# A change to a kernel

A Trainium2 kernel in Tile for eight cores. Each change is traced through the code before it is run; then its result is given, and at the end why.

## The inputs

From the reference program:

~~~python
D_MODEL = 1024
BATCH = 1
SEQ = 256
DEPTH = 1
DEC_BATCH = 1
DEC_SEQ = 2048
PAST_LEN = 128
D_MIX = D_MODEL
N_MIXERS = 4
D_BRANCH = D_MIX // N_MIXERS
N_GROUPS = 4
D_GROUP = D_BRANCH // N_GROUPS
POOL_WINDOWS = (2, 4, 8, 16)
CHUNK = 128
GRID_W = 64
NA_KH_MAX = 8
NA_KW = 16
N_IN_SLICES = 11
D_IN = N_IN_SLICES * D_BRANCH
RMS_EPS = 1e-6
LN_EPS = 1e-5
kernel_name = "hybrid_parallel_group_encoder"
_first_inputs = setup_float32
_narrow_inputs = setup_float32
_drawn_inputs = setup_float32
def setup_float32(seed: int = 0) -> dict:
    key = jax.random.key(0)
    ks = jax.random.split(key, 17)
    f32 = jnp.float32
    n = lambda k, s: jax.random.normal(k, s, f32)
    return {
        "x_prompt": n(ks[0], (BATCH, SEQ, D_MODEL)),
        "x_sample": n(ks[1], (DEC_BATCH, DEC_SEQ, D_MODEL)),
        "c_prompt": n(ks[2], (BATCH, D_MODEL)),
        "c_sample": n(ks[3], (DEC_BATCH, D_MODEL)),
        "norm_g": 1.0 + 0.02 * n(ks[4], (DEPTH, D_MODEL)),
        "w_ada": n(ks[5], (DEPTH, D_MODEL, 3 * D_MODEL)) * (0.5 * D_MODEL ** -0.5),
        "b_ada": 0.02 * n(ks[6], (DEPTH, 3 * D_MODEL)),
        "w_in": n(ks[7], (DEPTH, D_MODEL, D_IN)) * D_MODEL ** -0.5,
        "w_out": n(ks[8], (DEPTH, D_MIX, D_MODEL)) * D_MIX ** -0.5,
        "pool_w": n(ks[9], (DEPTH, N_GROUPS, D_GROUP, D_GROUP)) * D_GROUP ** -0.5,
        "pool_scale": 1.0 + 0.02 * n(ks[10], (DEPTH, D_BRANCH)),
        "sgu_norm_g": 1.0 + 0.02 * n(ks[11], (DEPTH, D_BRANCH)),
        "sgu_w": n(ks[12], (DEPTH, N_GROUPS, CHUNK, CHUNK)) * CHUNK ** -0.5,
        "sgu_b": 1.0 + 0.02 * n(ks[13], (DEPTH, N_GROUPS, CHUNK)),
        "fnet_w": n(ks[14], (DEPTH, N_GROUPS, D_GROUP, D_GROUP)) * D_GROUP ** -0.5,
        "na_rpb": 0.1 * n(ks[15], (DEPTH, N_GROUPS, 2 * NA_KH_MAX - 1, 2 * NA_KW - 1)),
        "final_norm_g": 1.0 + 0.02 * n(ks[16], (D_MODEL,)),
    }
def setup_float32(seed=0):
    import zlib
    import numpy as np
    out = dict(_first_inputs(seed))
    spreads = {}
    factors = {'norm_g': 8.0,
     'b_ada': 4.513,
     'pool_scale': 8.0,
     'sgu_norm_g': 8.0,
     'sgu_b': 8.0,
     'na_rpb': 8.0,
     'final_norm_g': 2.864}
    for name, (base, spread) in spreads.items():
        noise = np.random.default_rng([zlib.crc32(name.encode()), seed]).standard_normal(out[name].shape)
        drawn = base * np.exp(spread * noise) if base else spread * noise
        out[name] = __import__('jax').numpy.asarray(drawn.astype(out[name].dtype))
    for name, factor in factors.items():
        out[name] = (out[name] * factor).astype(out[name].dtype)
    return out
def setup_float32(seed=0):
    out = dict(_narrow_inputs(seed))
    wider = {'pool_scale': 4.62,
     'sgu_norm_g': 6.08,
     'sgu_b': 6.27,
     'na_rpb': 7.51,
     'final_norm_g': 3.37}
    for name, times in wider.items():
        mean = out[name].mean()
        out[name] = (mean + times * (out[name] - mean)).astype(out[name].dtype)
    return out
def setup_float32(seed=0):
    import zlib
    import numpy as np
    out = dict(_drawn_inputs(seed))
    spreads = {}
    factors = {}
    for name, (base, spread) in spreads.items():
        noise = np.random.default_rng([zlib.crc32(name.encode()), seed]).standard_normal(out[name].shape)
        drawn = base * np.exp(spread * noise) if base else spread * noise
        out[name] = __import__('jax').numpy.asarray(drawn.astype(out[name].dtype))
    for name, factor in factors.items():
        out[name] = (out[name] * factor).astype(out[name].dtype)
    return out
def setup_inputs():
    return {k: jnp.asarray(v).astype(jnp.bfloat16) for k, v in setup_float32(0).items()}
~~~

## The kernel

This version passes the check below.

~~~python
import numpy as np
import ml_dtypes
from concourse import mybir
import concourse.bass as bass
from concourse.libnrt import PhysicalAddress, get_dma_mask_from_physical, logical_to_physical_core_id
BF = mybir.dt.bfloat16
F32 = mybir.dt.float32
AF = mybir.ActivationFunctionType
ALU = mybir.AluOpType
AX = ("core_a", "core_b", "hbm")
G8 = [list(range(8))]
NEG = -1.0e30
def input_shard_spec():
    return {"w_ada": (None, None, AX), "b_ada": (None, AX)}
def _bf(a):
    return np.ascontiguousarray(np.asarray(a, dtype=np.float64).astype(np.float32)).astype(ml_dtypes.bfloat16)
def _tables():
    t = {}
    t["ident"] = _bf(np.eye(128))
    p = np.arange(128)[:, None, None]
    lt = np.arange(8)[None, :, None]
    l = lt * 128 + p
    par, m = np.meshgrid(np.arange(2), np.arange(128), indexing="ij")
    ct = np.zeros((8, 128, 8, 2, 256))
    for i in range(8):
        k = (256 * i + 2 * m + par).reshape(-1)[None, None, :]
        ang = 2 * np.pi * ((l * k) % 2048) / 2048
        ct[i, :, :, 0] = np.cos(ang)
        ct[i, :, :, 1] = np.sin(ang)
    t["dft"] = _bf(ct)
    pt = np.zeros((8, 128, 2, 2, 32))
    l2 = np.arange(2)[None, :, None] * 128 + np.arange(128)[:, None, None]
    for i in range(8):
        k = (32 * i + np.arange(32))[None, None, :]
        ang = 2 * np.pi * ((l2 * k) % 256) / 256
        pt[i, :, :, 0] = np.cos(ang)
        pt[i, :, :, 1] = np.sin(ang)
    c = np.arange(64)
    C = np.cos(2 * np.pi * np.outer(c, c) / 64)
    Sn = -np.sin(2 * np.pi * np.outer(c, c) / 64)
    bd = np.zeros((128, 2, 128))
    for h in range(2):
        bd[64 * h:64 * h + 64, 0, 64 * h:64 * h + 64] = C
        bd[64 * h:64 * h + 64, 1, 64 * h:64 * h + 64] = Sn
    hm = np.ones((8, 128, 32))
    hm[0, :, 0:8] = 0
    hm[7, :, 8:16] = 0
    hm[0, :, 16:24] = 0
    hm[7, :, 24:32] = 0
    ic = np.zeros((8, 128, 2, 288))
    for i in range(8):
        for g, w in enumerate((2, 4, 8, 16)):
            for L, n, o in ((2048, 256, 0), (256, 32, 256)):
                tt = n * i + np.arange(n)
                lo = np.clip(tt - w // 2, 0, L)
                hi = np.clip(tt - w // 2 + w, 0, L)
                ic[i, 64 * (g % 2):64 * (g % 2) + 64, g // 2, o:o + n] = 1.0 / (hi - lo)
    cm = np.zeros((128, 2, 40))
    for half in range(2):
        cc = 32 * half + 31 - np.arange(32)
        cst = np.clip(cc - 8, 0, 48)
        kc = np.arange(64)
        ok = (kc[None] >= cst[:, None]) & (kc[None] < cst[:, None] + 16)
        mm = np.where(ok, 0.0, NEG)
        cm[:, half] = np.tile(mm[:, (0 if half == 0 else 24):(40 if half == 0 else 64)], (4, 1))
    sel = np.zeros((8, 128, 4))
    sel[:, :, 1] = 1
    sel[:, :, 3] = 1
    sel[0, :, 0], sel[0, :, 1] = 1, 0
    sel[7, :, 2], sel[7, :, 3] = 1, 0
    rep = lambda a: np.broadcast_to(a.reshape(1, 128, -1), (8, 128, a.size // 128))
    t["blob"] = _bf(np.concatenate([hm, sel, rep(cm), rep(bd), ic.reshape(8, 128, -1), pt.reshape(8, 128, -1)], axis=2))
    return t
def kernel(tc, ins, outs):
    nc = tc.nc
    T = {k: nc.inline_tensor(v, name="tab_" + k) for k, v in _tables().items()}
    POOLE = [mybir.EngineType.Pool]
    def popc(m):
        return bin(m).count("1")
    def phys(arm, rank):
        base = arm.logical - arm.logical % 8
        return PhysicalAddress.from_phys(
            logical_to_physical_core_id(base + rank, arm.pa.node_id, trn_type="TRN2"), arm.pa.node_id)
    def send(cc, arm, d, dst, src, sem, local=None):
        t = phys(arm, d)
        m = get_dma_mask_from_physical(arm.pa.phys, t.phys)
        cc.remote_dma(dst, src, remote_sem=sem, pid=t.pnc, routing_id=t.rid, dma_engine_mask=m, local_sem=local)
        return popc(m)
    def expect(arm, plan):
        r = arm.logical % 8
        return sum(popc(get_dma_mask_from_physical(phys(arm, s).phys, arm.pa.phys))
                   for s in range(8) for e in plan(s) if e[0] == r)
    import contextlib
    es = contextlib.ExitStack()
    with es:
        es.enter_context(tc.manual_schedule())
        sb = es.enter_context(tc.sbuf_pool(name="sb", bufs=1))
        wk = es.enter_context(tc.sbuf_pool(name="wk", bufs=2))
        ps = es.enter_context(tc.psum_pool(name="ps", bufs=8))
        def S(name, shape, dt=BF):
            return sb.tile(shape, dt, name=name)
        def P(shape, dt=F32, name="pb"):
            return ps.tile(shape, dt, name=name, tag="bank")
        xe = S("xe", [128, 2, 8, 256])
        wada = xe[:].rearrange("p a b c -> p (a b c)")[:, 0:3072].rearrange("p (k c) -> p k c", k=8)
        cvec = S("cvec", [128, 2, 8])
        xt = S("xt", [128, 3, 1024])
        bada = S("bada", [1, 384])
        wsrc = ins["w_ada"][0].rearrange("(p k) c -> p k c", k=8)
        ident = S("ident", [128, 128])
        rows = S("rows", [12, 128])
        ones = S("ones", [1, 2])
        ssq = S("ssq", [128, 3], F32)
        mhalf = S("mhalf", [128, 1], F32)
        zz = S("zz", [1, 128])
        dmy = S("dmy", [1, 2])
        cth = S("cth", [128, 2, 8])
        csil = S("csil", [128, 2, 8])
        bdw = S("bdw", [128, 2, 2, 128])
        qbd = S("qbd", [128, 2, 9, 4, 32])
        pbias = S("pbias", [128, 4, 64])
        pbufs = [S("pb%d" % i, [128, 8, 64]) for i in range(4)]
        for tl, v in [(ones, 1.0), (mhalf, -0.5), (ssq, 1.0), (zz, 0.0), (qbd, 0.0), (bdw, 0.0), (pbias, NEG)] + [(pb, 0.0) for pb in pbufs]:
            nc.vector.memset(tl[:], v)
        nc.sync.dma_start(out=ident[:], in_=T["ident"][:, :])
        for h in range(2):
            nc.sync.dma_start(out=wada[:, 4 * h:4 * h + 4], in_=wsrc[:, 4 * h:4 * h + 4])
        nc.gpsimd.dma_start(out=cvec[:, 0, :], in_=ins["c_sample"][0].rearrange("(p k) -> p k", k=8))
        nc.gpsimd.dma_start(out=cvec[:, 1, :], in_=ins["c_prompt"][0].rearrange("(p k) -> p k", k=8))
        pidA = nc.scalar.partition_id()
        for t in range(2):
            nc.scalar.dma_start(out=xt[:, t, :], in_=ins["x_sample"][0, bass.ds(pidA * 256 + 128 * t, 128), :])
        nc.scalar.dma_start(out=xt[0:32, 2, :], in_=ins["x_prompt"][0, bass.ds(pidA * 32, 32), :])
        nc.scalar.dma_start(out=xt[32:40, 2, :], in_=ins["x_prompt"][0, bass.ds((pidA * 32 + 248) % 256, 8), :])
        pidP = nc.gpsimd.partition_id()
        nc.gpsimd.dma_start(out=xt[40:48, 2, :], in_=ins["x_prompt"][0, bass.ds((pidP * 32 + 32) % 256, 8), :])
        nc.gpsimd.dma_start(out=xt[48:56, 2, :], in_=ins["x_sample"][0, bass.ds((pidP * 256 + 2040) % 2048, 8), :])
        nc.gpsimd.dma_start(out=xt[56:64, 2, :], in_=ins["x_sample"][0, bass.ds((pidP * 256 + 256) % 2048, 8), :])
        nc.scalar.activation(out=dmy[:], in_=ones[:], func=AF.Gelu_apprx_tanh)
        nc.scalar.activation(out=cth[:], in_=cvec[:], func=AF.Tanh, scale=0.5)
        nc.vector.scalar_tensor_tensor(out=csil[:], in0=cth[:], scalar=1.0, in1=cvec[:], op0=ALU.add, op1=ALU.mult)
        nc.vector.tensor_scalar(out=csil[:], in0=csil[:], scalar1=0.5, scalar2=None, op0=ALU.mult)
        nc.sync.dma_start(out=bada[:], in_=ins["b_ada"][:, :])
        nc.sync.dma_start(out=rows[0:8], in_=ins["norm_g"][0].rearrange("(k p) -> k p", p=128))
        winb = S("winb", [128, 4, 8, 256])
        A_IN, A_G, B_U, B_V, B_G, C_IN, C_G, D_Q, D_K, D_V, D_G = range(11)
        ORDER = (D_V, D_K, C_IN, B_V, D_Q, A_IN, B_U, D_G, B_G, A_G, C_G)
        win = {s: winb[:, i % 4] for i, s in enumerate(ORDER)}
        def load_win(s):
            nc.sync.dma_start(out=win[s], in_=ins["w_in"][0][:, s * 256:(s + 1) * 256].rearrange("(k p) c -> p k c", p=128))
        load_win(D_V)
        nc.sync.dma_start(out=rows[8:10], in_=ins["pool_scale"][0].rearrange("(k p) -> k p", p=128))
        nc.sync.dma_start(out=rows[10:12], in_=ins["sgu_norm_g"][0].rearrange("(k p) -> k p", p=128))
        scr = nc.dram_tensor("rpb_scr", [1, 2048], BF)
        nc.gpsimd.dma_start(out=scr[0:1, 64:1924], in_=ins["na_rpb"].rearrange("o h a b -> o (h a b)"))
        pad = scr[0:1, 0:1]
        nc.gpsimd.dma_start(out=bass.AP(tensor=pad.tensor, offset=pad.offset, ap=[[2048, 1], [1924, 2], [1, 64]]), in_=zz[0:1, :].rearrange("o (a b) -> o a b", a=2))
        blob = S("blob", [128, 1076])
        pidS = nc.sync.partition_id()
        nc.sync.dma_start(out=blob[:], in_=T["blob"][bass.ds(pidS, 1)].rearrange("o p c -> (o p) c"))
        hmask = blob[:, 0:32]
        cmask = blob[:, 36:116].rearrange("p (h c) -> p h c", h=2)
        cs64 = blob[:, 116:372].rearrange("p (f c) -> p f c", f=2)
        icnt = blob[:, 372:948].rearrange("p (a c) -> p a c", a=2)
        dftp = blob[:, 948:1076].rearrange("p (l f c) -> p l f c", l=2, f=2)
        sel = S("sel", [128, 4], F32)
        btab = S("btab", [128, 2, 15, 40])
        rtab = S("rtab", [128, 15, 48])
        mod_s = S("mod_s", [128, 3, 2], F32)
        modl = S("modl", [128, 8, 6], F32)
        landx = S("landx", [128, 8, 512])
        vE = S("vE", [128, 6, 256])
        kT = [S("kT%d" % ct, [128, 12, 64]) for ct in range(2)]
        landkp = S("landkp", [128, 8, 64])
        landpp = S("landpp", [128, 2, 768])
        kp = S("kp", [128, 2, 32])
        gx = S("gx", [128, 2, 256])
        pp = S("pp", [32, 3, 256])
        halo = [ap for tl in (kT[0], kT[1]) for ap in (tl[:, 0:4, :], tl[:, 8:12, :])] + [vE[:, 0:2, :], vE[:, 4:6, :]]
        def plan_m(r):
            return [((r + j) % 8, modl[:, r, :], mod_s[:].rearrange("p t i -> p (t i)")) for j in range(8)]
        def plan_kv(r):
            out = []
            for d in range(8):
                prv = d - 1 if d else 1
                nxt = d + 1 if d < 7 else 6
                for src_rank, s0 in ((prv, 0), (nxt, 8)):
                    if src_rank == r:
                        for ct in range(2):
                            out.append((d, kT[ct][:, s0:s0 + 4, :], kT[ct][:, 4:8, :]))
                        out.append((d, vE[:, s0 // 2:s0 // 2 + 2, :], vE[:, 2:4, :]))
            for j in range(8):
                out.append(((r + j) % 8, landkp[:, r, :], kp[:].rearrange("p a b -> p (a b)")))
            return out
        def plan_x(r):
            return [((r + j) % 8, landx[:, r, :], gx[:].rearrange("p t c -> p (t c)")) for j in range(8)]
        def plan_p(r):
            return [((r + j) % 8, landpp[32 * (r % 4):32 * (r % 4) + 32, r // 4, :], pp[:].rearrange("p a b -> p (a b)")) for j in range(8)]
        ces = es.enter_context(contextlib.ExitStack())
        coll = ces.enter_context(tc.collective(replica_groups=G8, shared_outs=[modl[:], landx[:], landkp[:], landpp[:]] + halo, sems=5))
        def exchange(plan, sem, acq):
            for arm in tc.SwitchCoreId(POOLE, n=128):
                r = arm.logical % 8
                sent[arm.logical] = sent.get(arm.logical, 0) + sum(send(coll, arm, d, dst, src, sem, coll.sems[4]) for d, dst, src in plan(r))
                coll.wait_inc(sem, expect(arm, plan), acquire=acq)
        mps = P([128, 3, 2])
        for t in range(3):
            for k in range(8):
                nc.tensor.matmul(mps[:, t, :], wada[:, k, t * 128:(t + 1) * 128], csil[:, :, k], start=(k == 0), stop=False)
            nc.tensor.matmul(mps[:, t, :], bada[0:1, t * 128:(t + 1) * 128], ones[:], start=False, stop=True)
        junk = S("junk", [128, 1024])
        junk2 = S("junk2", [128, 1024])
        rstd = S("rstd", [128, 3], F32)
        xn = S("xn", [128, 3, 1024])
        NTOK = (128, 128, 64)
        cps = P([128, 16], BF)
        nc.tensor.transpose(cps[:, 0:8], rows[0:8], ident[0:8, 0:8])
        cols = S("cols", [128, 16], F32)
        def f_rstd(a, b):
            nc.vector.tensor_scalar(out=rstd[:, a:b], in0=ssq[:, a:b], scalar1=1.0 / 1024, scalar2=1e-6, op0=ALU.mult, op1=ALU.add)
            nc.gpsimd.tensor_tensor(out=rstd[:, a:b], in0=rstd[:, a:b], in1=mhalf[:].broadcast_to([128, b - a]), op=ALU.pow)
        def f_xn(t):
            n = NTOK[t]
            nc.vector.tensor_scalar(out=xn[0:n, t], in0=xt[0:n, t], scalar1=rstd[0:n, t:t + 1], scalar2=None, op0=ALU.mult)
        nc.scalar.activation(out=junk[:], in_=xt[:, 1], func=AF.Square, accum_out=ssq[:, 1:2])
        nc.vector.tensor_tensor_reduce(out=junk2[:], in0=xt[:, 0], in1=xt[:, 0], scale=1.0, scalar=0.0, op0=ALU.mult, op1=ALU.add, accum_out=ssq[:, 0:1])
        nc.scalar.activation(out=junk[0:64], in_=xt[0:64, 2], func=AF.Square, accum_out=ssq[0:64, 2:3])
        f_rstd(0, 1)
        nc.vector.tensor_copy(out=mod_s[:], in_=mps[:])
        for s in ORDER[1:4]:
            nc.vector.tensor_copy(out=win[s][0:1, 0, 0:1], in_=mod_s[0:1, 2, 0:1])
            load_win(s)
        sent = {}
        exchange(plan_m, coll.sems[0], [modl[:]])
        modv = modl[:].rearrange("p r (t i) -> p (r t) i", i=2)
        tpA = [P([128, 4, 256], BF), P([128, 4, 256], BF)]
        tpB = P([128, 8, 64], BF)
        f_xn(0)
        nc.vector.tensor_copy(out=cols[:, 0:8], in_=cps[:, 0:8])
        f_rstd(1, 3)
        f_xn(1)
        f_xn(2)
        for t in range(3):
            n = NTOK[t]
            for k in range(8):
                dst = tpA[k // 4][:, k % 4, t * 128:(t + 1) * 128] if t < 2 else tpB[:, k, :]
                nc.tensor.transpose(dst, xn[0:n, t, k * 128:(k + 1) * 128], ident[0:n, 0:n])
        for h in range(4):
            src = scr[0:1, 0:1]
            src = bass.AP(tensor=src.tensor, offset=src.offset + 64 - 24 + 465 * h, ap=[[1, 32], [31, 15], [1, 48]])
            nc.scalar.dma_start(out=rtab[32 * h:32 * h + 32], in_=src)
        amul = S("amul", [128, 8, 2], F32)
        nc.vector.scalar_tensor_tensor(out=amul[:], in0=modv[:, 8:16, :], scalar=1.0,
                                       in1=cols[:, 0:8].rearrange("p (k o) -> p k o", o=1).broadcast_to([128, 8, 2]),
                                       op0=ALU.add, op1=ALU.mult)
        hT = S("hT", [128, 8, 320])
        sguw = S("sguw", [128, 4, 128])
        nc.sync.dma_start(out=sguw[:], in_=ins["sgu_w"][0].rearrange("h p q -> p h q"))
        for which, nm in ((0, "pool_w"), (1, "fnet_w")):
            for h in range(2):
                nc.sync.dma_start(out=bdw[64 * h:64 * h + 64, which, :, 64 * h:64 * h + 64],
                                  in_=ins[nm][0].rearrange("(ct h) c d -> h c ct d", h=2)[h])
        bB = S("bB", [128, 2, 128])
        for h in range(2):
            srcb = ins["sgu_b"][0, h:h + 1, :]
            nc.sync.dma_start(out=bB[64 * h:64 * h + 64], in_=bass.AP(tensor=srcb.tensor, offset=srcb.offset, ap=[[0, 64], [256, 2], [1, 128]]))
        for k in range(8):
            src = tpA[k // 4][:, k % 4, :]
            if k < 4:
                nc.vector.tensor_scalar(out=hT[:, k, 0:256], in0=src, scalar1=amul[:, k, 0:1], scalar2=modv[:, k, 0:1], op0=ALU.mult, op1=ALU.add)
            else:
                nc.scalar.activation(out=hT[:, k, 0:256], in_=src, func=AF.Identity, scale=amul[:, k, 0:1], bias=modv[:, k, 0:1])
        for lo, hi, idx in ((256, 304, 1), (304, 320, 0)):
            n = hi - lo
            nc.vector.tensor_tensor(out=hT[:, :, lo:hi], in0=tpB[:, :, lo - 256:hi - 256], in1=amul[:, :, idx:idx + 1].broadcast_to([128, 8, n]), op=ALU.mult)
            nc.vector.tensor_tensor(out=hT[:, :, lo:hi], in0=hT[:, :, lo:hi], in1=modv[:, 0:8, idx:idx + 1].broadcast_to([128, 8, n]), op=ALU.add)
        gb = S("gb", [128, 8, 2])
        nc.vector.tensor_scalar(out=gb[:], in0=modv[:, 16:24, :], scalar1=0.5, scalar2=None, op0=ALU.mult)
        for half in range(2):
            nc.gpsimd.tensor_tensor(out=btab[:, half], in0=rtab[:, :, 8 - 8 * half:48 - 8 * half], in1=cmask[:, half:half + 1, :].broadcast_to([128, 15, 40]), op=ALU.add)
        bias = S("bias", [128, 4, 2, 8, 40])
        for a in range(4):
            nc.gpsimd.tensor_copy(out=bias[:, a], in_=btab[:, :, 3:11, :])
        nc.gpsimd.tensor_copy(out=pbias[:, :, bass.ds((pidP % 2) * 24, 40)], in_=btab[:, bass.ds(pidP % 2, 1), bass.ds(7 - pidP // 2, 4), :].rearrange("p o r c -> p (o r) c"))
        def proj_ch(s, ct, n=288):
            p_ = P([128, 512])
            for k in range(8):
                nc.tensor.matmul(p_[:, 0:n], win[s][:, k, ct * 128:(ct + 1) * 128], hT[:, k, 0:n], start=(k == 0), stop=(k == 7))
            return p_
        def proj_tok(s, t):
            p_ = P([128, 512])
            for k in range(8):
                nc.tensor.matmul(p_[:, 0:256], hT[:, k, t * 128:t * 128 + 128], win[s][:, k, :], start=(k == 0), stop=(k == 7))
            return p_
        prm = P([128, 3, 2, 32])
        def proj_prm(i, s):
            for ct in range(2):
                for k in range(8):
                    nc.tensor.matmul(prm[:, i, ct, :], win[s][:, k, ct * 128:(ct + 1) * 128], hT[:, k, 256:288], start=(k == 0), stop=(k == 7))
        for t in range(2):
            p_ = proj_tok(D_V, t)
            nc.scalar.copy(out=vE[:, 2 + t, :], in_=p_[:, 0:256])
        proj_prm(1, D_V)
        load_win(D_Q)
        for ct in range(2):
            p_ = proj_ch(D_K, ct)
            nc.scalar.copy(out=kT[ct][:, 4:8, :].rearrange("p s c -> p (s c)"), in_=p_[:, 0:256])
            nc.vector.tensor_copy(out=kp[:, ct, :], in_=p_[:, 256:288])
        exchange(plan_kv, coll.sems[1], halo + [landkp[:]])
        load_win(A_IN)
        gBt = S("gBt", [128, 1024])
        gB = gBt[:]
        for hf in range(2):
            gps = P([128, 512])
            for k in range(4):
                nc.tensor.matmul(gps[:, k * 128:(k + 1) * 128], gb[:, 4 * hf + k, 0:1].broadcast_to([128, 128]), ident[:], start=True, stop=True)
            nc.scalar.copy(out=gB[:, hf * 512:(hf + 1) * 512], in_=gps[:])
        wout = S("wout", [128, 8, 1024])
        dft = S("dft", [128, 8, 2, 256])
        fng = S("fng", [128, 1024])
        dsrc = T["dft"][bass.ds(pidS, 1)].rearrange("o p a b c -> (o p) a b c")
        def load_wout(i):
            nc.sync.dma_start(out=wout[:, 2 * i:2 * i + 2], in_=ins["w_out"][0].rearrange("(k p) c -> p k c", p=128)[:, 2 * i:2 * i + 2])
        nc.vector.tensor_copy(out=sel[:], in_=blob[:, 32:36])
        for a in range(4):
            for lo, hi, d0, c0 in ((0, 4 - a, 11, 0), (8 - a, 8, 3 - a, 2)):
                if hi <= lo:
                    continue
                v = bias[:, a, :, lo:hi, :]
                nc.vector.tensor_scalar(out=v, in0=v, scalar1=sel[:, c0 + 1:c0 + 2], scalar2=None, op0=ALU.mult)
                for half in range(2):
                    nc.vector.scalar_tensor_tensor(out=bias[:, a, half, lo:hi, :], in0=btab[:, half, d0:d0 + hi - lo, :], scalar=sel[:, c0:c0 + 1], in1=bias[:, a, half, lo:hi, :], op0=ALU.mult, op1=ALU.add)
        for t in range(2):
            p_ = proj_tok(C_IN, t)
            nc.scalar.copy(out=gx[:, t, :], in_=p_[:, 0:256])
        exchange(plan_x, coll.sems[2], [landx[:]])
        proj_prm(0, C_IN)
        load_win(B_U)
        gv = S("gv", [128, 3, 256], F32)
        for t in range(2):
            p_ = proj_tok(B_V, t)
            nc.scalar.activation(out=gv[:, t], in_=p_[:, 0:256], func=AF.Gelu_apprx_tanh)
        proj_prm(2, B_V)
        load_win(D_G)
        load_wout(0)
        load_wout(1)
        prs = S("prs", [128, 3, 2, 32])
        nc.vector.tensor_copy(out=prs[:], in_=prm[:])
        def f_dq(ct):
            p_ = proj_ch(D_Q, ct)
            for hh in range(2):
                sl = slice(64 * hh, 64 * hh + 64)
                src = p_[sl, 0:288].rearrange("p (t q) -> p t q", q=32)[:, :, ::-1]
                if hh:
                    nc.scalar.mul(out=qbd[sl, ct, :, 2 * ct + hh, :], in_=src, mul=0.125)
                else:
                    nc.vector.tensor_scalar(out=qbd[sl, ct, :, 2 * ct + hh, :], in0=src, scalar1=0.125, scalar2=None, op0=ALU.mult)
        f_dq(0)
        prt = P([32, 3, 2, 128], BF)
        for i in range(3):
            for ct in range(2):
                nc.tensor.transpose(prt[:, i, ct, :], prs[:, i, ct, :], ident[:])
        nc.scalar.activation(out=gv[0:32, 2], in_=prt[:, 2].rearrange("p a b -> p (a b)"), func=AF.Gelu_apprx_tanh)
        nc.vector.tensor_copy(out=pp[:, 0:2, :].rearrange("p a b -> p (a b)"), in_=prt[:, 0:2].rearrange("p a b c -> p (a b c)"))
        vnt = S("vnt", [128, 2, 256])
        mv = S("mv", [128, 3, 2], F32)
        nc.vector.memset(mv[:], 1.0)
        lrs = S("lrs", [128, 3], F32)
        for t in range(3):
            n = 128 if t < 2 else 32
            st = wk.tile([128, 6], F32, name="st")
            nc.vector.bn_stats(out=st[0:n], in_=gv[0:n, t])
            nc.vector.bn_aggr(out=mv[0:n, t], in_=st[0:n])
        nc.vector.tensor_scalar(out=lrs[:], in0=mv[:, :, 1], scalar1=1e-5, scalar2=None, op0=ALU.add)
        nc.gpsimd.tensor_tensor(out=lrs[:], in0=lrs[:], in1=mhalf[:].broadcast_to([128, 3]), op=ALU.pow)
        f_dq(1)
        for t in (2, 0, 1):
            n = 128 if t < 2 else 32
            dst = vnt[:, t, :] if t < 2 else pp[:, 2, :]
            nc.vector.tensor_scalar(out=dst, in0=gv[0:n, t], scalar1=mv[0:n, t, 0:1], scalar2=lrs[0:n, t:t + 1], op0=ALU.subtract, op1=ALU.mult)
        exchange(plan_p, coll.sems[3], [landpp[:]])
        vO = S("vO", [128, 5, 256])
        nc.gpsimd.dma_start(out=vO[0:64], in_=vE[64:128, 0:5, :])
        nc.gpsimd.dma_start(out=vO[64:128], in_=vE[0:64, 1:6, :])
        load_win(B_G)
        abuf = S("abuf", [128, 2, 272])
        abufp = S("abufp", [128, 2, 48])
        for ct in range(2):
            p_ = proj_ch(A_IN, ct, 320)
            nc.scalar.copy(out=abuf[:, ct, 8:264], in_=p_[:, 0:256])
            nc.scalar.copy(out=abufp[:, ct, 8:40], in_=p_[:, 256:288])
            nc.vector.tensor_tensor(out=abufp[:, ct, 0:8], in0=p_[:, 288:296], in1=hmask[:, 0:8], op=ALU.mult)
            nc.vector.tensor_tensor(out=abufp[:, ct, 40:48], in0=p_[:, 296:304], in1=hmask[:, 8:16], op=ALU.mult)
            nc.vector.tensor_tensor(out=abuf[:, ct, 0:8], in0=p_[:, 304:312], in1=hmask[:, 16:24], op=ALU.mult)
            nc.vector.tensor_tensor(out=abuf[:, ct, 264:272], in0=p_[:, 312:320], in1=hmask[:, 24:32], op=ALU.mult)
        load_win(A_G)
        xpT = S("xpT", [128, 8, 32])
        load_wout(2)
        load_wout(3)
        xpp = P([128, 8, 32], BF)
        for k in range(8):
            nc.tensor.transpose(xpp[:, k, :], xt[0:32, 2, k * 128:(k + 1) * 128], ident[0:32, 0:32])
        nc.scalar.copy(out=xpT[:], in_=xpp[:])
        cps2 = P([128, 16], BF)
        nc.tensor.transpose(cps2[:, 0:12], rows[:], ident[0:12, 0:12])
        nc.vector.tensor_copy(out=cols[:, 8:12], in_=cps2[:, 8:12])
        pscale = cols[:, 8:10]
        sgug = cols[:, 10:12]
        pl = S("pl", [128, 2, 288])
        g_ = nc.gpsimd
        for buf, n, o in ((abuf, 256, 0), (abufp, 32, 256)):
            W = n + 16
            s2 = wk.tile([128, 2, 272], BF, name="s2")
            s4 = wk.tile([128, 2, 272], BF, name="s4")
            s8 = wk.tile([128, 272], BF, name="s8")
            s16 = wk.tile([128, 272], BF, name="s16")
            g_.tensor_tensor(out=s2[:, :, 1:W], in0=buf[:, :, 0:W - 1], in1=buf[:, :, 1:W], op=ALU.add)
            g_.tensor_tensor(out=s4[:, :, 2:W - 1], in0=s2[:, :, 1:W - 2], in1=s2[:, :, 3:W], op=ALU.add)
            g_.tensor_tensor(out=s8[:, 4:W - 3], in0=s4[:, 1, 2:W - 5], in1=s4[:, 1, 6:W - 1], op=ALU.add)
            g_.tensor_tensor(out=s16[:, 8:W - 8], in0=s8[:, 4:W - 12], in1=s8[:, 12:W - 4], op=ALU.add)
            for src, sl, ct in ((s2[0:64, 0], slice(0, 64), 0), (s4[64:128, 0], slice(64, 128), 0), (s8[0:64], slice(0, 64), 1), (s16[64:128], slice(64, 128), 1)):
                g_.tensor_tensor(out=pl[sl, ct, o:o + n], in0=src[:, 8:8 + n], in1=icnt[sl, ct, o:o + n], op=ALU.mult)
            g_.tensor_tensor(out=pl[:, :, o:o + n], in0=pl[:, :, o:o + n], in1=buf[:, :, 8:8 + n], op=ALU.subtract)
        wos = S("wos", [128, 8, 1024])
        for k in range(5):
            g_.tensor_tensor(out=wos[:, k, :], in0=wout[:, k, :], in1=gB, op=ALU.mult)
        def f_wos(k):
            nc.vector.tensor_tensor(out=wos[:, k, :], in0=wout[:, k, :], in1=gB, op=ALU.mult)
        yT = S("yT", [128, 8, 288])
        u = S("u", [128, 2, 288])
        sg = {nm: S("sg_" + nm, [128, 2, 288]) for nm in "abcd"}
        def f_bu(ct):
            p_ = proj_ch(B_U, ct)
            return lambda: nc.scalar.activation(out=u[:, ct, :], in_=p_[:, 0:288], func=AF.Gelu_apprx_tanh)
        def f_gate(s, nm, ct):
            p_ = proj_ch(s, ct)
            def fin_():
                th = wk.tile([128, 288], BF, name="th")
                nc.scalar.activation(out=th[:], in_=p_[:, 0:288], func=AF.Tanh, scale=0.5)
                nc.vector.scalar_tensor_tensor(out=sg[nm][:, ct, :], in0=th[:], scalar=1.0, in1=p_[:, 0:288], op0=ALU.add, op1=ALU.mult)
                if nm == "b" and ct == 1:
                    nc.vector.tensor_tensor(out=u[:], in0=u[:], in1=sg["b"][:], op=ALU.mult)
            return fin_
        for ct in range(2):
            f_bu(ct)()
        load_win(C_G)
        for i in range(2):
            nc.sync.dma_start(out=dft[:, 4 * i:4 * i + 4], in_=dsrc[:, 4 * i:4 * i + 4])
        nc.sync.dma_start(out=fng[:], in_=ins["final_norm_g"][:].rearrange("(o d) -> o d", o=1).broadcast_to([128, 1024]))
        fill = [lambda ct=ct, s=s, nm=nm: f_gate(s, nm, ct) for s, nm in ((D_G, "d"), (B_G, "b"), (A_G, "a"), (C_G, "c")) for ct in range(2)]
        ppb = S("ppb", [128, 4, 64])
        tiles = [None] + [(a, half) for a in range(4) for half in range(2)]
        st_ = {}
        opst = {}
        def att_scores(j):
            if tiles[j] is None:
                s_ps = P([128, 4, 64])
                for ct in range(2):
                    nc.tensor.matmul(s_ps[:], qbd[:, ct, 8].rearrange("p h q -> p (h q)"), landkp[:, :, ct * 32:ct * 32 + 32], start=(ct == 0), stop=(ct == 1))
                bb, W, pb = pbias[:], 256, ppb[:]
            else:
                a, half = tiles[j]
                kc0 = 24 * half
                s_ps = P([128, 8, 40])
                for ct in range(2):
                    nc.tensor.matmul(s_ps[:], qbd[:, ct, 2 * a + half].rearrange("p h q -> p (h q)"), kT[ct][:, a:a + 8, kc0:kc0 + 40], start=(ct == 0), stop=(ct == 1))
                bb, W, pb = bias[:, a, half], 320, pbufs[half * 2 + a % 2][:, :, kc0:kc0 + 40]
            st_[j] = (s_ps, bb, W, pb)
        def att_softmax(j):
            s_ps, bb, W, pb = st_[j]
            sc = wk.tile([128, 320], F32, name="sc")
            nm_ = wk.tile([128, 1], F32, name="nm_")
            fl = lambda ap: ap.rearrange("p r c -> p (r c)")
            nc.vector.tensor_tensor_reduce(out=sc[:, 0:W], in0=fl(s_ps[:]), in1=fl(bb), scale=-1.0, scalar=3.0e38, op0=ALU.add, op1=ALU.min, accum_out=nm_[:])
            sm = wk.tile([128, 1], F32, name="sm")
            nc.scalar.activation(out=pb, in_=sc[:, 0:W].rearrange("p (r c) -> p r c", c=W // (8 if W == 320 else 4)), func=AF.Exp, scale=-1.0, bias=nm_[:], accum_out=sm[:])
            st_[j] = sm
        def att_diag(j):
            sm = st_[j]
            nc.vector.reciprocal(out=sm[:], in_=sm[:])
            dg = wk.tile([128, 128], BF, name="dg")
            nc.vector.tensor_scalar(out=dg[:], in0=ident[:], scalar1=sm[:], scalar2=None, op0=ALU.mult)
            st_[j] = dg
        def att_tr(j):
            dg = st_[j]
            nb = 2 if tiles[j] is None else 4
            if tiles[j] is None:
                pb = ppb
            else:
                a, half = tiles[j]
                pb = pbufs[half * 2 + a % 2]
            pt = P([128, 4, 128])
            for b in range(nb):
                nc.tensor.matmul(pt[:, b, :], pb[:, 2 * b:2 * b + 2, :].rearrange("p r c -> p (r c)"), dg[:], start=True, stop=True)
            pts = wk.tile([128, 4, 128], BF, name="pts")
            nc.scalar.copy(out=pts[:, 0:nb], in_=pt[:, 0:nb])
            st_[j] = pts
        def att_pv(j):
            pts = st_[j]
            if tiles[j] is None:
                ops = P([128, 2, 64])
                for ct in range(2):
                    for b in range(2):
                        nc.tensor.matmul(ops[:, ct, :], landpp[:, b, 256 + ct * 128:384 + ct * 128], pts[:, b, ct * 64:ct * 64 + 64], start=(b == 0), stop=(b == 1))
                for hh in range(2):
                    sl = slice(64 * hh, 64 * hh + 64)
                    nc.vector.tensor_tensor(out=yT[sl, 6:8, 256:288], in0=ops[sl, :, 32 * hh:32 * hh + 32][:, :, ::-1], in1=sg["d"][sl, :, 256:288], op=ALU.mult)
                return
            a, half = tiles[j]
            if half == 0:
                opst[a] = P([128, 2, 2, 64])
            ops = opst[a]
            vv = vE if a % 2 == 0 else vO
            for ct in range(2):
                for b in range(4):
                    nc.tensor.matmul(ops[:, ct, half, :], vv[:, a // 2 + b, ct * 128:(ct + 1) * 128], pts[:, b, ct * 64:ct * 64 + 64], start=(b == 0), stop=(b == 3))
            if half == 1:
                for hh in range(2):
                    sl = slice(64 * hh, 64 * hh + 64)
                    nc.vector.tensor_tensor(out=yT[sl, 6:8, a * 64:a * 64 + 64].rearrange("p c (h q) -> p c h q", q=32), in0=ops[sl, :, :, 32 * hh:32 * hh + 32][:, :, :, ::-1], in1=sg["d"][sl, :, a * 64:a * 64 + 64].rearrange("p c (h q) -> p c h q", q=32), op=ALU.mult)
        lx = landx[:].rearrange("p r (t c) -> p (r t) c", t=2)
        cw = S("cw", [128, 2, 2, 128])
        sc_s = float(1.0 / np.sqrt(2048.0 * 64.0))
        sc_p = float(1.0 / np.sqrt(256.0 * 64.0))
        pq = S("pq", [128, 2, 2, 288])
        def f_fold(i):
            nc.vector.tensor_tensor(out=xe[:, i], in0=lx[:, 0:8, :], in1=lx[:, 8:16, :], op=ALU.subtract if i else ALU.add)
        def f_cw():
            cwps = P([128, 2, 2, 128])
            for f in range(2):
                for ct in range(2):
                    nc.tensor.matmul(cwps[:, f, ct, :], cs64[:, f, :], bdw[:, 1, ct, :], start=True, stop=True)
            nc.scalar.copy(out=cw[:], in_=cwps[:])
        def f_dft(ct, f):
            p_ = P([128, 512])
            for par in range(2):
                for lt in range(8):
                    nc.tensor.matmul(p_[:, par * 128:(par + 1) * 128], xe[:, par, lt, ct * 128:(ct + 1) * 128], dft[:, lt, f, par * 128:(par + 1) * 128], start=(lt == 0), stop=(lt == 7))
            for lt in range(2):
                nc.tensor.matmul(p_[:, 256:288], landpp[:, lt, ct * 128:(ct + 1) * 128], dftp[:, lt, f, :], start=(lt == 0), stop=(lt == 1))
            def fin_():
                nc.scalar.mul(out=pq[:, f, ct, 0:256], in_=p_[:, 0:256], mul=sc_s)
                nc.scalar.mul(out=pq[:, f, ct, 256:288], in_=p_[:, 256:288], mul=sc_p)
            return fin_
        pidV = nc.vector.partition_id()
        swT = S("swT", [128, 4, 128])
        swTp = S("swTp", [128, 4, 32])
        bBp = S("bBp", [128, 2, 32])
        landvn = S("landvn", [128, 256])
        def f_sgu0():
            swps = P([128, 4, 128], BF)
            for h in range(4):
                nc.tensor.transpose(swps[:, h, :], sguw[:, h, :], ident[:])
            nc.scalar.copy(out=swT[:], in_=swps[:])
            nc.vector.tensor_copy(out=swTp[:], in_=swT[:, :, bass.ds((pidV % 4) * 32, 32)])
            nc.vector.tensor_copy(out=bBp[:], in_=bB[:, :, bass.ds((pidV % 4) * 32, 32)])
            nc.vector.tensor_copy(out=landvn[:], in_=landpp[:, bass.ds(pidV // 4, 1), 512:768].rearrange("p o c -> p (o c)"))
        def f_sgu(ct):
            p_ = P([128, 2, 256])
            q_ = P([128, 64])
            for t in range(2):
                nc.tensor.matmul(p_[:, t, :], vnt[:, t, ct * 128:(ct + 1) * 128], swT[:, 2 * ct:2 * ct + 2, :], start=True, stop=True)
            nc.tensor.matmul(q_[:], landvn[:, ct * 128:(ct + 1) * 128], swTp[:, 2 * ct:2 * ct + 2, :], start=True, stop=True)
            def fin_():
                for hh in range(2):
                    sl = slice(64 * hh, 64 * hh + 64)
                    nc.vector.scalar_tensor_tensor(out=yT[sl, 2 + ct, 0:256].rearrange("p (t q) -> p t q", t=2), in0=p_[sl, :, hh * 128:hh * 128 + 128], scalar=sgug[sl, ct:ct + 1], in1=bB[sl, ct:ct + 1, :].broadcast_to([64, 2, 128]), op0=ALU.mult, op1=ALU.add)
                    nc.vector.scalar_tensor_tensor(out=yT[sl, 2 + ct, 256:288], in0=q_[sl, hh * 32:hh * 32 + 32], scalar=sgug[sl, ct:ct + 1], in1=bBp[sl, ct, :], op0=ALU.mult, op1=ALU.add)
                nc.vector.tensor_tensor(out=yT[:, 2 + ct, :], in0=yT[:, 2 + ct, :], in1=u[:, ct, :], op=ALU.mult)
            return fin_
        def f_poolproj():
            for ct in range(2):
                p_ = P([128, 512])
                nc.tensor.matmul(p_[:, 0:288], bdw[:, 0, ct, :], pl[:, ct, :], start=True, stop=True)
                nc.vector.scalar_tensor_tensor(out=yT[:, ct, :], in0=p_[:, 0:288], scalar=pscale[:, ct:ct + 1], in1=sg["a"][:, ct, :], op0=ALU.mult, op1=ALU.mult)
        def f_fz():
            for ct in range(2):
                p_ = P([128, 512])
                for f in range(2):
                    nc.tensor.matmul(p_[:, 0:288], cw[:, f, ct, :], pq[:, f, ct, :], start=(f == 0), stop=(f == 1))
                nc.vector.tensor_tensor(out=yT[:, 4 + ct, 0:256].rearrange("p (m r) -> p r m", r=2), in0=p_[:, 0:256].rearrange("p (r m) -> p r m", r=2), in1=sg["c"][:, ct, 0:256].rearrange("p (m r) -> p r m", r=2), op=ALU.mult)
                nc.vector.tensor_tensor(out=yT[:, 4 + ct, 256:288], in0=p_[:, 256:288], in1=sg["c"][:, ct, 256:288], op=ALU.mult)
        fin0 = winb[:].rearrange("p a b c -> p (a b c)").rearrange("p (r d) -> p r d", r=8)
        finA = xe[:].rearrange("p a b c -> p (a b c)").rearrange("p (r d) -> p r d", r=4)
        finB = dft[:].rearrange("p a b c -> p (a b c)").rearrange("p (r d) -> p r d", r=4)
        def fin(t, rows, r0, r1):
            if t == 0:
                return fin0[rows, r0:r1, :]
            return finA[rows, r0:r1, :] if r0 < 4 else finB[rows, r0 - 4:r1 - 4, :]
        finp = hT[:].rearrange("p a b -> p (a b)")[:, 0:2048].rearrange("p (t d) -> p t d", t=2)
        fo = [xn[:, t] for t in range(3)]
        KO = (0, 1, 2, 3, 4, 5, 6, 7)
        nfs = [0]
        def new_fs():
            nfs[0] += 1
            return S("fs%d" % nfs[0], [128, 4], F32)
        def sq_act(fs, c, src, rows):
            nc.scalar.activation(out=junk[rows, c * 512:(c + 1) * 512], in_=src[rows], func=AF.Square, accum_out=fs[rows, c:c + 1])
        def norm_p(fs, rows):
            nc.vector.tensor_scalar(out=fs[rows, 2:3], in0=fs[rows, 0:1], scalar1=fs[rows, 1:2], scalar2=1024e-6, op0=ALU.add, op1=ALU.add)
            nc.gpsimd.tensor_tensor(out=fs[rows, 3:4], in0=fs[rows, 2:3], in1=mhalf[rows], op=ALU.pow)
        def norm_b(fs, t, halves, rows):
            for c in range(2):
                cs = slice(c * 512, (c + 1) * 512)
                nc.vector.scalar_tensor_tensor(out=fo[t][rows, cs], in0=halves[c][rows], scalar=fs[rows, 3:4], in1=fng[rows, cs], op0=ALU.mult, op1=ALU.mult)
        halves = [[], []]
        def f_out(t, c, k0, k1, rows=None):
            cs = slice(c * 512, (c + 1) * 512)
            if k0 == 0:
                halves[t].append(P([128, 512])[:])
                nc.tensor.matmul(halves[t][c], ident[:], xt[:, t, cs], start=True, stop=False)
            r = rows or slice(0, 128)
            for k in range(k0, k1):
                nc.tensor.matmul(halves[t][c][r], yT[:, k, t * 128 + r.start:t * 128 + r.stop], wos[:, k, cs], start=False, stop=(k == 7))
        pst = {}
        def f_po():
            po = P([128, 8, 32])
            for j in range(8):
                for q, k in enumerate(KO):
                    nc.tensor.matmul(po[:, j, :], wout[:, k, j * 128:(j + 1) * 128], yT[:, k, 256:288], start=(q == 0), stop=(q == 7))
            rp = S("rp", [128, 8, 32], F32)
            rpb = S("rpb", [128, 8, 32])
            def fin_():
                nc.vector.tensor_tensor(out=rp[:], in0=po[:], in1=gb[:, :, 1:2].broadcast_to([128, 8, 32]), op=ALU.mult)
                nc.vector.tensor_tensor(out=rpb[:], in0=rp[:], in1=xpT[:], op=ALU.add)
            pst["rpb"] = rpb
            return fin_
        def f_po2():
            pot = P([32, 8, 128], BF)
            for j in range(8):
                nc.tensor.transpose(pot[:, j, :], pst["rpb"][:, j, :], ident[:])
            potf = pot[:].rearrange("p a b -> p (a b)")
            pst["pot"] = [potf[:, 0:512], potf[:, 512:1024]]
        def close_first():
            for arm in tc.SwitchCoreId(POOLE, n=128):
                coll.wait_inc(coll.sems[4], sent[arm.logical], acquire_for_writing=[mod_s[:], kp[:], gx[:], pp[:], kT[0][:, 4:8, :], kT[1][:, 4:8, :], vE[:, 2:4, :]], block_collective=True)
            ces.close()
        F = lambda fn, *x: (lambda: fn(*x))
        fl = lambda i: fill[i]
        slots = {
            0: [fl(0), fl(1), fl(2)],
            1: [f_sgu0, fl(3), fl(4)],
            2: [fl(5), fl(6), F(f_sgu, 0)],
            3: [F(f_sgu, 1), fl(7), F(f_dft, 0, 0)],
            4: [F(f_dft, 0, 1), F(f_dft, 1, 0), f_cw],
        }
        dve_extra = {1: [F(f_fold, 0)], 2: [F(f_fold, 1)], 3: [F(f_wos, 5)], 4: [F(f_wos, 6), F(f_wos, 7)]}
        run = lambda f: f() if f else None
        for j in range(5):
            f1, f2, f3 = slots[j]
            if j:
                att_tr(j - 1)
            att_scores(j)
            att_softmax(j)
            e1 = run(f1)
            if j:
                att_pv(j - 1)
            run(e1)
            e2 = run(f2)
            att_diag(j)
            for f in dve_extra.get(j, []):
                f()
            run(e2)
            run(run(f3))
        AL, LO, HI, PR = slice(0, 128), slice(0, 64), slice(64, 128), slice(0, 32)
        grp = lambda r: (r + 2) // 2 - 1
        def send_out(piece, t, rows):
            for arm in tc.SwitchCoreId(POOLE, n=128):
                r = arm.logical % 8
                if r:
                    send(cc, arm, 0, fin(t, rows, r, r + 1)[:, 0, :], fo[t][rows], cc.sems[1 + 4 * piece + grp(r)])
        att_tr(4)
        att_scores(5)
        att_softmax(5)
        e = f_dft(1, 1)
        att_pv(4)
        att_diag(5)
        e()
        close_first()
        cc = es.enter_context(tc.collective(replica_groups=G8, shared_outs=[finp, fin0, finA, finB], sems=13))
        f_poolproj()
        f_out(0, 0, 0, 4)
        f_fz()
        nc.vector.tensor_scalar(out=fng[:], in0=fng[:], scalar1=32.0, scalar2=None, op0=ALU.mult)
        att_tr(5)
        att_scores(6)
        att_softmax(6)
        f_out(0, 0, 4, 8)
        fs0 = new_fs()
        att_pv(5)
        sq_act(fs0, 0, halves[0][0], AL)
        att_diag(6)
        f_out(0, 1, 0, 8)
        att_tr(6)
        sq_act(fs0, 1, halves[0][1], AL)
        att_scores(7)
        att_softmax(7)
        norm_p(fs0, AL)
        po_fin = f_po()
        att_diag(7)
        norm_b(fs0, 0, halves[0], AL)
        send_out(0, 0, AL)
        att_pv(6)
        po_fin()
        f_out(1, 0, 0, 6)
        att_tr(7)
        att_scores(8)
        att_softmax(8)
        f_po2()
        f_out(1, 1, 0, 3)
        att_pv(7)
        f_out(1, 1, 3, 6)
        att_diag(8)
        fs2 = new_fs()
        for c in range(2):
            sq_act(fs2, c, pst["pot"][c], PR)
        norm_p(fs2, PR)
        f_out(1, 0, 6, 8, LO)
        att_tr(8)
        f_out(1, 1, 6, 8, LO)
        norm_b(fs2, 2, pst["pot"], PR)
        for arm in tc.SwitchCoreId(POOLE, n=128):
            r = arm.logical % 8
            send(cc, arm, 0, finp[32 * (r % 4):32 * (r % 4) + 32, r // 4, :], fo[2][PR, :], cc.sems[0])
        fsA, fsB = new_fs(), new_fs()
        for c in range(2):
            nc.scalar.copy(out=junk2[LO, c * 512:(c + 1) * 512], in_=halves[1][c][LO])
        att_pv(8)
        nc.scalar.activation(out=junk[LO], in_=junk2[LO], func=AF.Square, accum_out=fsA[LO, 0:1])
        f_out(1, 0, 6, 8, HI)
        f_out(1, 1, 6, 8, HI)
        nc.vector.tensor_scalar(out=fsA[LO, 2:3], in0=fsA[LO, 0:1], scalar1=1024e-6, scalar2=None, op0=ALU.add)
        nc.gpsimd.tensor_tensor(out=fsA[LO, 3:4], in0=fsA[LO, 2:3], in1=mhalf[LO], op=ALU.pow)
        sq_act(fsB, 0, halves[1][0], HI)
        sq_act(fsB, 1, halves[1][1], HI)
        norm_p(fsB, HI)
        nc.vector.tensor_scalar(out=junk2[LO], in0=junk2[LO], scalar1=fsA[LO, 3:4], scalar2=None, op0=ALU.mult)
        nc.vector.tensor_tensor(out=fo[1][LO], in0=junk2[LO], in1=fng[LO], op=ALU.mult)
        send_out(1, 1, LO)
        nc.scalar.mul(out=junk2[HI, 512:1024], in_=halves[1][1][HI], mul=fsB[HI, 3:4])
        nc.vector.scalar_tensor_tensor(out=fo[1][HI, 0:512], in0=halves[1][0][HI], scalar=fsB[HI, 3:4], in1=fng[HI, 0:512], op0=ALU.mult, op1=ALU.mult)
        nc.vector.tensor_tensor(out=fo[1][HI, 512:1024], in0=junk2[HI, 512:1024], in1=fng[HI, 512:1024], op=ALU.mult)
        send_out(2, 1, HI)
        PIECES = [(0, AL), (1, LO), (1, HI)]
        for arm in tc.SwitchCoreId(POOLE, n=128):
            if arm.logical % 8 == 0:
                pc = lambda s_: popc(get_dma_mask_from_physical(phys(arm, s_).phys, arm.pa.phys))
                cc.wait_inc(cc.sems[0], sum(pc(s_) for s_ in range(8)), acquire=[finp])
                for i, (t, rows) in enumerate(PIECES):
                    for g in range(4):
                        rs = [r for r in range(1, 8) if grp(r) == g]
                        cc.wait_inc(cc.sems[1 + 4 * i + g], sum(pc(r) for r in rs), acquire=[fin(t, rows, rs[0], rs[-1] + 1)])
        osrc = outs[1][0].rearrange("(r t p) d -> t p r d", r=8, t=2)
        for i, (t, rows) in enumerate(PIECES):
            nc.sync.dma_start(cond=(pidS < 1), out=osrc[t, rows, 0, :], in_=fo[t][rows])
            for g in range(4):
                rs = [r for r in range(1, 8) if grp(r) == g]
                nc.sync.dma_start(cond=(pidS < 1), out=osrc[t, rows, rs[0]:rs[-1] + 1, :], in_=fin(t, rows, rs[0], rs[-1] + 1))
            if i == 0:
                nc.sync.dma_start(cond=(pidS < 1), out=outs[0][0].rearrange("(t p) d -> p t d", p=128), in_=finp)
~~~

## The check

Each version is built for the chip and then run in the instruction-level simulator with its race detector on. The run must end, and the outputs must be finite and agree with the reference within bounds. A version can fail by a data race, a semaphore race, a deadlock, NaN or inf, wrong values, a read of memory that it has not written, or a refusal by the build. The simulator fills memory that was never written with NaN and refuses most reads of bytes that still belong to an earlier tile. Tile gives a tile its slot at its first write; tiles of one tag take their slots in the order in which the code first writes them, while other ready work may be reordered; a deadlock over slots is found when the kernel is built. The race detector takes semaphore waits and drains, with what follows from them, as order. Queue order serves between TensorE's matmuls and transposes, except in the row-tile case below; on another engine it does not order a compute instruction's write after an earlier compute instruction's read, whatever the distance. It also counts as data races, when nothing orders them, two engines on one PSUM bank and 32-partition quadrant, reads included; two matmuls from different row tiles of one tiling mode into one bank and quadrant; and two Pool instructions in which different Q7 cores both read or both write the same 16 partitions, the cores being counted from each operand's start partition. A wait on an engine's compute instruction covers its earlier compute instructions. Most reads of SBUF or PSUM bytes last written under another tensor's name are refused, padding included.

## Change 1, to the kernel above

~~~diff
--- before.py
+++ after.py
@@ -395,8 +395,6 @@
             nc.vector.tensor_tensor(out=abuf[:, ct, 264:272], in0=p_[:, 312:320], in1=hmask[:, 24:32], op=ALU.mult)
         load_win(A_G)
         xpT = S("xpT", [128, 8, 32])
-        load_wout(2)
-        load_wout(3)
         xpp = P([128, 8, 32], BF)
         for k in range(8):
             nc.tensor.transpose(xpp[:, k, :], xt[0:32, 2, k * 128:(k + 1) * 128], ident[0:32, 0:32])
@@ -422,7 +420,7 @@
                 g_.tensor_tensor(out=pl[sl, ct, o:o + n], in0=src[:, 8:8 + n], in1=icnt[sl, ct, o:o + n], op=ALU.mult)
             g_.tensor_tensor(out=pl[:, :, o:o + n], in0=pl[:, :, o:o + n], in1=buf[:, :, 8:8 + n], op=ALU.subtract)
         wos = S("wos", [128, 8, 1024])
-        for k in range(5):
+        for k in range(7):
             g_.tensor_tensor(out=wos[:, k, :], in0=wout[:, k, :], in1=gB, op=ALU.mult)
         def f_wos(k):
             nc.vector.tensor_tensor(out=wos[:, k, :], in0=wout[:, k, :], in1=gB, op=ALU.mult)
@@ -444,6 +442,8 @@
         for ct in range(2):
             f_bu(ct)()
         load_win(C_G)
+        load_wout(2)
+        load_wout(3)
         for i in range(2):
             nc.sync.dma_start(out=dft[:, 4 * i:4 * i + 4], in_=dsrc[:, 4 * i:4 * i + 4])
         nc.sync.dma_start(out=fng[:], in_=ins["final_norm_g"][:].rearrange("(o d) -> o d", o=1).broadcast_to([128, 1024]))
@@ -595,9 +595,9 @@
             nfs[0] += 1
             return S("fs%d" % nfs[0], [128, 4], F32)
         def sq_act(fs, c, src, rows):
-            nc.scalar.activation(out=junk[rows, c * 512:(c + 1) * 512], in_=src[rows], func=AF.Square, accum_out=fs[rows, c:c + 1])
+            nc.scalar.activation(out=junk[rows, c * 512:(c + 1) * 512], in_=src[rows], func=AF.Square, scale=1.0 / 32, accum_out=fs[rows, c:c + 1])
         def norm_p(fs, rows):
-            nc.vector.tensor_scalar(out=fs[rows, 2:3], in0=fs[rows, 0:1], scalar1=fs[rows, 1:2], scalar2=1024e-6, op0=ALU.add, op1=ALU.add)
+            nc.vector.tensor_scalar(out=fs[rows, 2:3], in0=fs[rows, 0:1], scalar1=fs[rows, 1:2], scalar2=1e-6, op0=ALU.add, op1=ALU.add)
             nc.gpsimd.tensor_tensor(out=fs[rows, 3:4], in0=fs[rows, 2:3], in1=mhalf[rows], op=ALU.pow)
         def norm_b(fs, t, halves, rows):
             for c in range(2):
@@ -639,29 +639,32 @@
         fl = lambda i: fill[i]
         slots = {
             0: [fl(0), fl(1), fl(2)],
-            1: [f_sgu0, fl(3), fl(4)],
-            2: [fl(5), fl(6), F(f_sgu, 0)],
-            3: [F(f_sgu, 1), fl(7), F(f_dft, 0, 0)],
+            1: [fl(3), fl(4), f_sgu0],
+            2: [fl(5), F(f_sgu, 0), fl(6)],
+            3: [fl(7), F(f_sgu, 1), F(f_dft, 0, 0)],
             4: [F(f_dft, 0, 1), F(f_dft, 1, 0), f_cw],
         }
-        dve_extra = {1: [F(f_fold, 0)], 2: [F(f_fold, 1)], 3: [F(f_wos, 5)], 4: [F(f_wos, 6), F(f_wos, 7)]}
+        dve_extra = {1: [F(f_fold, 0)], 2: [F(f_fold, 1)], 4: [F(f_wos, 7)]}
         run = lambda f: f() if f else None
+        e3 = None
         for j in range(5):
             f1, f2, f3 = slots[j]
             if j:
                 att_tr(j - 1)
             att_scores(j)
             att_softmax(j)
+            run(e3)
             e1 = run(f1)
             if j:
                 att_pv(j - 1)
-            run(e1)
             e2 = run(f2)
             att_diag(j)
+            run(e1)
             for f in dve_extra.get(j, []):
                 f()
             run(e2)
-            run(run(f3))
+            e3 = run(f3)
+        run(e3)
         AL, LO, HI, PR = slice(0, 128), slice(0, 64), slice(64, 128), slice(0, 32)
         grp = lambda r: (r + 2) // 2 - 1
         def send_out(piece, t, rows):
@@ -681,7 +684,6 @@
         f_poolproj()
         f_out(0, 0, 0, 4)
         f_fz()
-        nc.vector.tensor_scalar(out=fng[:], in0=fng[:], scalar1=32.0, scalar2=None, op0=ALU.mult)
         att_tr(5)
         att_scores(6)
         att_softmax(6)
@@ -726,10 +728,10 @@
         for c in range(2):
             nc.scalar.copy(out=junk2[LO, c * 512:(c + 1) * 512], in_=halves[1][c][LO])
         att_pv(8)
-        nc.scalar.activation(out=junk[LO], in_=junk2[LO], func=AF.Square, accum_out=fsA[LO, 0:1])
+        nc.scalar.activation(out=junk[LO], in_=junk2[LO], func=AF.Square, scale=1.0 / 32, accum_out=fsA[LO, 0:1])
         f_out(1, 0, 6, 8, HI)
         f_out(1, 1, 6, 8, HI)
-        nc.vector.tensor_scalar(out=fsA[LO, 2:3], in0=fsA[LO, 0:1], scalar1=1024e-6, scalar2=None, op0=ALU.add)
+        nc.vector.tensor_scalar(out=fsA[LO, 2:3], in0=fsA[LO, 0:1], scalar1=1e-6, scalar2=None, op0=ALU.add)
         nc.gpsimd.tensor_tensor(out=fsA[LO, 3:4], in0=fsA[LO, 2:3], in1=mhalf[LO], op=ALU.pow)
         sq_act(fsB, 0, halves[1][0], HI)
         sq_act(fsB, 1, halves[1][1], HI)
~~~

### Trace

1. The hunks, in the diff's order.
 - (a) `load_wout(2)` and `load_wout(3)` go from after `load_win(A_G)`. They write `wout[:, 4:6]` and `wout[:, 6:8]`.
 - (b) The Pool loop for `wos` becomes `range(7)`; it reads `wout[:, 0..6]` and `gB`, and writes `wos[:, 0..6]`.
 - (c) `load_wout(2)` and `load_wout(3)` come back after `load_win(C_G)`, on the SP queue.
 - (d) `sq_act` gains `scale=1.0 / 32`; `norm_p` uses 1e-6.
 - (e) `slots` 1 to 3 are reordered; `dve_extra` loses `f_wos` 5 and 6. Final steps become deferred: `e1` runs after `att_diag`, `e3` in the next trip after the softmax. PSUM tag `bank` (8 slots) is touched.
 - (f) The multiplication of `fng` by 32 goes.
 - (g) The `fsA` sum gains the scale and 1e-6.

2. Hunk (d), (f), (g): does the normalisation still agree? Before, rstd was (sum + 1024e-6)^-0.5 and the weight was 32·g, hence g/sqrt(sum/1024 + 1e-6). Now Square of x/32 sums to sum/1024, and 1e-6 is added. The users are `fs0` and `fs2` (through `sq_act` and `norm_p`), `fsA` (its own lines, both altered) and `fsB` (through `sq_act` and `norm_p`). All read `fng`, no longer scaled. The algebra is the same for every one. The Trainium skill's ScalarE page gives func(scale·in + bias), so an immediate scale is legal.

3. Hunk (e), data order. `fill` is d0, d1, b0, b1, a0, a1, c0, c1.
 - Trip j=0: fl(0), fl(1) and fl(2) issue their matmuls; the final steps of d0 and d1 run in the trip, and b0's is kept in `e3`.
 - Trip j=1: `run(e3)` finishes b0 before `att_pv(0)`, which needs only `sg["d"]`. Then b1 finishes by `run(e1)`, which also does `u[:] *= sg["b"]`, both halves of which exist. a0 finishes by `run(e2)`; `f_sgu0` is last and returns None, so `e3` is None.
 - Trip j=2: `f_sgu(0)` reads `swT`, `swTp` and `landvn`, made at j=1, and its final step reads `u`, already gated. `f_fold(1)` completes `xe`. c0 is kept.
 - Trip j=3: c0 finishes, then c1, then `f_sgu(1)`. `f_dft(0, 0)` reads both folds, and its final step is kept.
 - Trip j=4: the kept step writes `pq` for (0,0) before `f_fz`, which follows the loop. `f_cw` returns None and `run` accepts that.

4. Hunk (e), slots of `bank`. Can a new tile wait on a tile whose last reader stands later in the code? The longest holder is `opst[a]`.
 - From `att_pv(1)` in trip 2 the first writes are: `ops`, the two of `f_sgu(0)`, fl(6), then trip 3's `pt`, `s_ps`, fl(7), then after `att_pv(2)` the two of `f_sgu(1)`. The eight tiles from `ops` through `p_` of `f_sgu(1)` fill the tag; the ninth, `q_`, takes the slot of `ops`, whose last reads stand in `att_pv(2)`, earlier in the code.
 - The tile before `ops`, fl(5), is read by `run(e1)` in trip 2, before `p_` of `f_sgu(1)`.
 - For `att_pv(3)` in trip 4: `ops`, two DFT tiles, `f_cw`, then `pt`, `s_ps`, `f_dft(1, 1)`. Is that count right? `slots[4]` has `f_dft(0, 1)` as f1, allocated before `att_pv(3)`, so after `ops` only one DFT tile follows; the span is shorter, six in all, before `att_pv(4)`.
 - Deferred tiles are held over two new tiles (`pt`, `s_ps`) only. No cycle appears.

5. Hunks (a) to (c): who writes `wout[:, 4..6]` before Pool reads it? `wout = S("wout", [128, 8, 1024])` is a fresh name in a pool of one buffer. Its writers in code order are:
 - `load_wout(0)` and `load_wout(1)` after `load_win(D_G)`, giving `wout[:, 2 * i:2 * i + 2]`, hence k = 0, 1 and 2, 3;
 - then, now, nothing until after `f_bu`. The memset list at the top holds `ones, mhalf, ssq, zz, qbd, bdw, pbias` and the `pbufs`, not `wout`.

6. The Pool loop by hand: k=0 reads `wout[:, 0]`, loaded. k=3 reads `wout[:, 3]`, loaded by i=1. k=4 reads `wout[:, 4, :]`, whose only writer is `load_wout(2)`; k=5 likewise; k=6 needs `load_wout(3)`. Both loads now stand after the loop, behind `for ct in range(2): f_bu(ct)()` and `load_win(C_G)`. In the version before, they stood ahead of the loop, and only k=4 used them on Pool.

7. Could the load run ahead of the Pool read all the same? Dependences are taken in code order: the read at k=4 comes first, the write by the DMA second, so the edge is read before write, and the load waits for Pool. `tc.manual_schedule()` is entered as well. The DMA therefore cannot fill these bytes in time, and no semaphore makes Pool wait on it. It is an ordered read of stale bytes rather than an unordered pair, so a race is not the expected label.

8. What do the bytes hold? Nothing in this kernel writes k = 4 to 6 of `wout` earlier; the simulator fills never-written memory with NaN. If the read were let through, `wos[:, 4..6]` would be NaN, and `f_out` multiplies `yT` by them for k up to 7, so the sample output would be NaN. The prompt path, `f_po`, reads `wout` itself long after the loads and would be correct. `f_wos(7)` at trip 4 also comes after `load_wout(3)`.

9. Do other places fail earlier? Up to the Pool loop the program is unchanged except for the missing loads. Space does not change: no tile is added. Operands of the widened loop are SBUF bf16 as for k=0 to 3, so the build has no new operand to refuse.

10. Weighing. The normalisation rewrite and the deferred final steps close. The moved loads do not: `g_.tensor_tensor(out=wos[:, k, :], in0=wout[:, k, :], ...)` at k=4 is met on every schedule before any writer of those bytes. The forecast is a read of never-written memory, with NaN in the output as the second-best description of the same fault.

Verdict before the run: it reads memory that it has not written, or goes out of bounds (chance of passing: 2 in 100).

### Result

The version read memory that it had not written, or went out of bounds.

~~~text
concourse.bass_interp.WorkerFailure: Worker process crashed during simulation: 3 (exit code 1), 5 (exit code 1)
Worker 3 raised RuntimeError: Attempt to read data for sbuf tensor wout_3451 (id: 54) accessed memory that's uninitialized
(The other workers' errors are in this exception's `raised`, and on stderr.)
~~~

## Trying a fix

Steps 6 to 8 found it: the message's uninitialized `wout_3451` on workers 3 and 5 is `wout[:, 4]`, which the `range(7)` loop reads before `load_wout(2)`. The loads must precede the loop in code; moving the loop down keeps the SP order that the change wanted.

~~~diff
--- before.py
+++ after.py
@@ -421,6 +421,4 @@
             g_.tensor_tensor(out=pl[:, :, o:o + n], in0=pl[:, :, o:o + n], in1=buf[:, :, 8:8 + n], op=ALU.subtract)
         wos = S("wos", [128, 8, 1024])
-        for k in range(7):
-            g_.tensor_tensor(out=wos[:, k, :], in0=wout[:, k, :], in1=gB, op=ALU.mult)
         def f_wos(k):
             nc.vector.tensor_tensor(out=wos[:, k, :], in0=wout[:, k, :], in1=gB, op=ALU.mult)
@@ -445,4 +443,6 @@
         load_wout(2)
         load_wout(3)
+        for k in range(7):
+            g_.tensor_tensor(out=wos[:, k, :], in0=wout[:, k, :], in1=gB, op=ALU.mult)
         for i in range(2):
             nc.sync.dma_start(out=dft[:, 4 * i:4 * i + 4], in_=dsrc[:, 4 * i:4 * i + 4])
~~~

All four `load_wout` calls now stand before the loop, so Pool waits for each block. No Pool instruction stands between the old place and the new one, and `f_bu` needs nothing from the loop, so no cycle arises. No tile is added. The deferred final steps and reordered `bank` tiles stand after the old fault in the code and could hide a second one; their live tiles stay below eight, so a pass is likely. Chance of passing: 90 in 100.

The patched version passed the check.

The pass confirms the order and shows no second fault in the simulator; the patched version was not run on a chip. The patch cures the fault and, by the code, gives up nothing: Pool issues the same instructions in the same order. The cause puts the error "on workers 3 and 5", but the message prints the read of `wout_3451` for worker 3 alone and no index; `wout[:, 4]` comes from the code.

## Why change 1 failed

The deciding rule comes from the code order: Tile takes dependencies in that order, so a load written after a read is ordered behind it and no wait holds Pool for it. Before the change, `load_wout(2)` stood ahead of `range(5)`, which protected k=4.

A chip would be harmed too, by the code: `wos[:, 4..6]` would be formed from whatever SBUF held, which spoils the sample output. Not run on a chip.

The trace in hindsight. Steps 5 to 7 decided it: the writers of `wout`, the loop by hand, and the dependency in code order.

Step 4's two counts hold. From the `ops` of `att_pv(1)` they are `ops`, `p_`, `q_`, fl(6), `pt`, `s_ps`, fl(7), `p_`: eight. From the `ops` of `att_pv(3)` they are that tile, `f_dft(1, 0)`, `f_cw`, `pt`, `s_ps` and `f_dft(1, 1)`: six, and the first listing with two DFT tiles is corrected in the step itself.

Step 4 is false at "Deferred tiles are held over two new tiles (`pt`, `s_ps`) only". That holds for `e3`; the tile of `e1` is held over those of `att_pv` and of the second entry of `slots`, in trip 2 over `ops` and the two of `f_sgu(0)`. Its "longest holder" also leaves out `halves[0][0]`, which `norm_b` reads after nine later tiles have been first written, in versions that pass; a ninth tile therefore need not take the slot of the first.

Step 8's NaN in the output was not run: the read was refused first. The patched version settles the deferred final steps and the rescaled norm in the simulator.

To carry over. When loads are moved later or a loop over their tile is widened, list for each index of the loop the load that writes it and check that the load stands earlier in the code.
